# A change to a kernel

A Trainium2 kernel in raw Bass. Each change is traced through the code before it is run; then its result is given, and at the end why.

## The inputs

From the reference program:

~~~python
D_MODEL = 1024
BATCH = 1
SEQ = 512
DEPTH = 2
PLE_DIM = 256
MLA_HEADS = 8
MLA_NOPE = 64
MLA_ROPE = 32
MLA_V = 64
MLA_QK = MLA_NOPE + MLA_ROPE
MLA_Q_LORA = 384
MLA_KV_LORA = 128
ROPE_THETA = 10000.0
Q_BLOCK = 128
FNET_GROUPS = 4
GQA_Q_HEADS = 8
GQA_KV_HEADS = 2
GQA_GROUP = GQA_Q_HEADS // GQA_KV_HEADS
GQA_HEAD_DIM = 64
WINDOW = 128
WIN_BLOCK = 128
FFN_DIM = -(-8 * D_MODEL // (3 * 256)) * 256
RMS_EPS = 1e-6
IN_SPLITS = (MLA_Q_LORA, MLA_KV_LORA, MLA_ROPE,
             GQA_Q_HEADS * GQA_HEAD_DIM, GQA_KV_HEADS * GQA_HEAD_DIM, GQA_KV_HEADS * GQA_HEAD_DIM,
             D_MODEL, D_MODEL, D_MODEL)
IN_COLS = sum(IN_SPLITS)
HEAD_DIM = 64
A_HEADS = 8
B_HEADS = 4
DILATED_CONFIGS = ((128, 1), (512, 4), (2048, 16))
MAX_WINDOW = 2048
A_WIDTH = A_HEADS * HEAD_DIM
B_QK_WIDTH = B_HEADS * 2 * HEAD_DIM
B_V_WIDTH = B_HEADS * 2 * HEAD_DIM
ATTN_IN = 3 * A_WIDTH + 2 * B_QK_WIDTH + B_V_WIDTH
ATTN_OUT = A_WIDTH + B_V_WIDTH
LRU_WIDTH = D_MODEL
def setup_inputs(seed=0):
    out = dict(first_inputs(seed))
    for name, value in second_inputs(seed + 1).items():
        if name != "x":
            out[name + "_2"] = value
    return out
def setup_inputs(seed=0):
    import zlib
    import numpy as np
    out = dict(_drawn_inputs(seed))
    spreads = {}
    factors = {'mla_q_norm': 4.023,
     'gqa_sink': 5.316,
     'attn_norm_2': 6.695,
     'a_q_norm_2': 8.0,
     'a_k_norm_2': 8.0,
     'b_q_norm_2': 8.0,
     'b_k_norm_2': 8.0,
     'b_sub_norm_2': 8.0,
     'b_lam_q1_2': 7.848,
     'b_lam_k1_2': 8.0,
     'rec_norm_2': 8.0,
     'rec_conv_b_2': 5.307,
     'rec_gate_a_b_2': 58.297,
     'rec_gate_x_b_2': 56.971,
     'ffn_norm_2': 5.825,
     'ffn_conv_b_2': 8.0}
    for name, (base, spread) in spreads.items():
        noise = np.random.default_rng([zlib.crc32(name.encode()), seed]).standard_normal(out[name].shape)
        drawn = base * np.exp(spread * noise) if base else spread * noise
        out[name] = __import__('jax').numpy.asarray(drawn.astype(out[name].dtype))
    for name, factor in factors.items():
        out[name] = (out[name] * factor).astype(out[name].dtype)
    return out
~~~

## The kernel

This version passes the check below. Parts that the changes do not touch are left out, as marked.

~~~python
from contextlib import ExitStack
import numpy as np
import concourse.bass as bass
from concourse import mybir
P = 128
SEQ = 512
ST = SEQ // P
DM = 1024
DT = DM // P
LAYERS = 2
FFN1 = 2816
FT1 = FFN1 // P
# ... lines 13 to 46 left out
CHUNK_STEPS = 16
STEPS_QKV = 6 * CHUNK_STEPS
def by_step(*firsts):
    return {step: n for n, step in enumerate(firsts)}
QK_TURNED = {23: (0, 1), 24: (2, 3), 39: (4, 5), 41: (6, 7), 71: (8, 9), 72: (10, 11), 87: (12, 13), 89: (14, 15)}
SCORED = by_step(25, 28, 30, 33, 35, 38, 40, 43, 45, 48, 50, 53, 55, 58, 60, 63, 74, 76, 78, 81, 83, 86, 88, 91, 93, 95)
MAP_TURNED = {33: 0, 35: 1, 38: 2, 40: 3, 43: 4, 45: 5, 48: 6, 50: 7, 53: 8, 55: 9, 58: 10, 60: 11, 63: 12, 65: 13, 68: 14, 70: 15, 81: 16, 83: 17, 86: 18, 88: 19, 91: 20, 93: 21, 95: 22}
MULTIPLIED = {53: (0, 1, 2, 3), 55: (4, 5), 58: (6, 7), 60: (8, 9), 63: (10, 11), 65: (12,), 68: (13,), 70: (14,), 72: (15,)}
HEAD_DONE = by_step(53, 58, 63, 72)
SUMMED, SPREAD = by_step(57, 62, 67, 76), by_step(61, 66, 71, 79)
BIAS_MADE = {48: 0, 50: 1, 66: 2, 68: 3, 84: 4, 85: 5, 93: 6, 94: 7}
ALONE = 26
MULTIPLIED_ALONE = {26: (16, 17), 27: (18, 19), 29: (20, 21), 30: (22, 23), 31: (24, 25), 32: (26, 27), 34: (28, 29), 35: (30, 31)}
PAIR_DONE = {27: 0, 30: 1, 32: 2, 35: 3}
SLOTS = 4
SPLIT_BY_DVE = (11, 12, 14, 15)
BLOCKS = 8
# ... lines 64 to 69 stand in the diff
I32 = mybir.dt.int32
ALU = mybir.AluOpType
ACT = mybir.ActivationFunctionType
AXX = mybir.AxisListType.X
def column_plan():
    at, n = {}, 0
    names = []
    for l in range(LAYERS):
        names += [(f"norm_mix_pre{l}", DT), (f"mla_q_norm{l}", QT), (f"mla_kv_norm{l}", 1),
                  (f"norm_mix_post{l}", DT), (f"norm_ffn_pre{l}", DT), (f"norm_ffn_post{l}", DT),
                  (f"norm_ple{l}", DT), (f"gqa_sink{l}", GQA_H), (f"ffn_norm_2{l}", DT)]
        names += [(f"ffn_conv_w_2{l}_{k}", 2 * FT2) for k in range(3)] + [(f"ffn_conv_b_2{l}", 2 * FT2)]
    names += [("attn_norm_20", DT), ("a_q_norm_20", 1), ("a_k_norm_20", 1), ("b_q_norm_20", 1),
              ("b_k_norm_20", 1), ("b_sub_norm_20", 1), ("rec_norm_20", DT)]
    names += [(f"rec_conv_w_20_{k}", DT) for k in range(4)]
    names += [(f"{v}0", DT) for v in ("rec_conv_b_2", "rec_gate_a_b_2", "rec_gate_x_b_2", "rec_a_param_2")]
    for name, tiles in names:
# ... lines 87 to 152 left out
class Stage:
    def __init__(self, kind, reps, units, tiles, per, *, u0, t0, base, rb=None, width=0, where=None, src=None, dst=None,
                 gain=None, n=0, stat=False, y=None, gy=None, t=0, made=None, kt=0, first=False, last=False, op=0, mode=None,
                 heads=0, comps=1, out=None, l=0, proj=None, rope=None, qk=None, att=None, res=None, norm=None, taps=0, ahead=None, put_off=False, last_square=None):
# ... lines 157 to 161 left out
        self.first, self.last, self.op, self.mode, self.heads, self.comps = first, last, op, mode, heads, comps
        self.out, self.l, self.proj, self.rope, self.qk, self.att = out, l, proj, rope, qk, att
# ... lines 164 to 166 left out
        self.rows, self.second, self.last_square = None, None, last_square
# ... lines 168 to 185 left out
def plan():
# ... lines 187 to 189 left out
        st = Stage(kind, reps, units, tiles, dict(per), u0=at[0], t0=at[1], base=dict(count), **opt)
# ... lines 191 to 196 left out
    def norm(rb, width, where="now", ahead=None, last=None):
# ... lines 198 to 202 left out
        if last is not None:
            per |= {"others_summed": 1, "others_ready": 1}
        return add("norm", per=per, rb=rb, width=width, where=where, ahead=None if ahead is None else early(ahead), last_square=last)
# ... lines 206 to 220 left out
    def branch(kt, src, first, last, op=None, norms=(), reps=4, t=0):
        op, per = need(kt) if op is None else op, {"gate_ready": 2} | ({} if first else {"product_ready": 2})
# ... lines 223 to 225 left out
    def out_y(src, kt, y, op=None):
        n, op = -(-kt // BLOCKS), need(kt) if op is None else op
# ... lines 228 to 236 left out
    def attention(mode, groups, out, **opt):
# ... lines 238 to 242 left out
        per |= {"gqa": {"scores_read": n, "bias_ready": n, "sinks_negated": 1}, "mla": {"max_ready": n, "scores_hi_ready": 2 * n // ST, "scores_lo_ready": 2 * n // ST}}[mode]
        host.att = add("carried", per=per, mode=mode, heads=groups, out=out, **opt)
# ... lines 245 to 256 left out
    for l in range(LAYERS):
# ... lines 258 to 269 left out
        attention("gqa", GQA_H // 2, "OC", l=l, proj=pr, made=fb)
# ... lines 271 to 282 left out
        bm.att.qk, heads.att = heads, bm.att
# ... lines 284 to 314 left out
    v.att = banded()
# ... lines 316 to 338 left out
def build(nc, wall, wnyq, xin, pin, posi, posc, cols, consts, gmask, dft, dftc, dil, lamv, out_):
    with ExitStack() as ctx:
        KB = 1024
        base = [RING]
        def place(name, shape, dt=F32, at=None):
            size = int(np.prod(shape[1:])) * 4
            if at is None:
                at = base[0]
                base[0] += -(-size // 32) * 32
            assert at + size <= nc.sbuf_usable_end, name
            return nc.alloc_sbuf_tensor_at(name, shape, dt, offset=at)
        def sem(name):
            return ctx.enter_context(nc.semaphore(name))
        MX, NM = place("MX", [P, 8]), place("NM", [P, 8])
        X = place("X", [P, DT, SEQ])
        h_at = base[0]
        HH, HL = place("HH", [P, DT, SEQ], F32R), place("HL", [P, DT, SEQ], F32R)
        YH = place("YH", [P, DT, SEQ], at=h_at + 16 * KB)
        w_at = base[0]
        WRAW = place("WRAW", [P, SLOTS, BLOCKS * P])
        WLO = place("WLO", [P, SLOTS, BLOCKS * P], F32R, at=w_at)
        WHI = place("WHI", [P, SLOTS, BLOCKS * P], F32R)
        SG = place("SG", [P, 4, SEQ])
        SQ, TM = place("SQ", [P, 2, SEQ]), place("TM", [P, 2, SEQ])
        ACC = place("ACC", [P, SEQ])
        RBX = place("RBX", [P, SEQ])
# ... lines 365 to 370 stand in the diff
        base[0] += -base[0] % LINE
        o_at = base[0]
        TDH, TDL = place("TDH", [P, 2, FGROUP], F32R), place("TDL", [P, 2, FGROUP], F32R)
        COS, SIN = place("COS", [P, SEQ]), place("SIN", [P, SEQ])
        GD = place("GD", [P, ST, 3 * P])
        s_at = o_at + 18 * KB
        DIL = place("DIL", [P, 3, SEQ], at=o_at)
        U = place("U", [P, 4, SEQ + 4], at=o_at + 6 * KB)
        LAMV = place("LAMV", [P, 4, HD], at=o_at + 17 * KB)
        LS, LT = place("LS", [P, 2], at=o_at + 16 * KB + 64), place("LT", [P, 2], at=o_at + 16 * KB + 96)
        LE = place("LE", [P, 2], at=o_at + 16 * KB + 128)
        SUBG = place("SUBG", [P, 1], at=o_at + 16 * KB + 192)
        GQ = place("GQ", [P, 2], at=o_at + 16 * KB + 160)
        SGX = place("SGX", [P, 2, SEQ], at=o_at + 14 * KB)
        WNRAW = place("WNRAW", [P, DM], at=o_at + 14 * KB)
        LR = place("LR", [P, 6, DT], at=o_at + 16 * KB + 256)
        base[0] = nc.sbuf_usable_end
        def work(name, shape, at, dt=F32):
            return place(name, shape, dt, at=s_at + int(at * KB))
# ... lines 390 to 414 left out
        PLE2 = [work("PLE20", [P, SEQ], 88), work("PLE21", [P, SEQ], 90), work("PLE22", [P, SEQ], 100), place("PLE23", [P, SEQ], at=o_at + 14 * KB)]
        QKV, PT2 = work("QKV", [P, ST, 3 * DM], 0), work("PT2", [P, TURNED // 2, SEQ], 48)
        HQ, SGY = work("HQ", [P, 16, SEQ], 64), work("SGY", [P, 2, SEQ], 96)
        BT2, UB1 = place("BT2", [P, 4, SEQ], at=o_at + 6 * KB), place("UB1", [P, SEQ], at=o_at + 14 * KB)
# ... lines 419 to 431 left out
        ps = [ctx.enter_context(nc.psum_tensor(f"ps{b}", [P, SEQ], F32)) for b in range(8)]
# ... lines 433 to 443 left out
        cst = sem("cst")
        S = {}
# ... lines 446 to 449 left out
        for st in STEPS:
            for name in st.per:
                sig(name)
        def repeat(e, st, body, peel=0):
# ... lines 454 to 466 left out
        def spans(mode, t):
            if mode == "gqa":
# ... lines 469 to 492 left out
        def probs_at(st, q, c=None):
            k = q % ring(st)
            A, s = (SG, 2 * k) if k < 2 else ((SGY, TM)[k - 2] if st.mode == "banded" else SGX, 0)
            return A[:, s:s + 2, :] if c is None else A[:, s + c, :]
        def carried(st):
            return st.kind == "carried"
        def turned_at(st, n):
            if carried(st):
                return {"gqa": PTG, "mla": PT}[st.mode][:, n % 4, :]
# ... lines 502 to 518 left out
        def previous_turn():
            order, before = ([], []), {}
            for m in range(CHUNK_STEPS, STEPS_QKV):
# ... lines 522 to 528 left out
                if m in SUMMED:
                    order[0].append(("sum", SUMMED[m]))
# ... lines 531 to 569 left out
        def qk_chunk(m):
            c = m // CHUNK_STEPS
            return QK_CHUNKS.index(c) if c in QK_CHUNKS else None
# ... lines 573 to 582 left out
        def first_of(st):
            return st.made is not None and st.made.kind == "init"
# ... lines 585 to 594 left out
        def _(sp):
            for h, u in ((None, 0), (0, None), (1, None), (2, None), (None, 1), (3, None), (4, None), (None, 2), (None, 3)):
                if u is None:
# ... lines 598 to 615 left out
        def _(pe):
            def weights(u):
                if isinstance(u, int) and u == 0:
                    pe.wait_ge(first_lo, 1)
                else:
                    pe.wait_ge(wt_lo, u)
            def three(out_, w_at, x_hi, x_lo, first, last):
                pe.matmul(out_, WHI[w_at], x_hi, start=first, stop=False)
                pe.matmul(out_, WHI[w_at], x_lo, start=False, stop=False)
                return pe.matmul(out_, WLO[w_at], x_hi, start=False, stop=last)
            def tile(st, j, k, r, src, kt, k0=0, ready=None, start=True, stop=True):
                weights(st.unit(j, r))
                s = st.unit(j) % SLOTS
                if start:
                    pe.wait_ge(bank_free[st.bank(k)], st.use(k, r))
                hi, lo = src
                for i in range(kt):
                    if ready is not None:
                        pe.wait_ge(S["operand_ready"], ready + k0 + i + 1)
# ... lines 635 to 643 stand in the diff
                pe.wait_ge(S["square_added"], st.at("square_added", 0))
                for s in range(ST):
                    mm = pe.matmul(stat_ps[:, s:s + 1], ACC[:, s * P:(s + 1) * P], ONES[:, 0:1], start=True, stop=True)
                if st.last_square is not None:
                    mm.then_inc(S["others_summed"], 1)
                    for s in range(ST):
                        if s == 0:
                            pe.wait_ge(S["square_half_ready"], st.last_square.at("square_half_ready", 1))
                        if s == ST // 2:
                            pe.wait_ge(S["square_ready"], st.last_square.at("square_ready", DT))
                        mm = pe.matmul(turn_ps[0][:, s:s + 1], SQ[:, 1, s * P:(s + 1) * P], ONES[:, 0:1], start=True, stop=True)
                mm.then_inc(S["norm_summed"], 1)
            def norm_spread(st):
                if st.where == "columns":
                    return
                pe.wait_ge(S["factors_ready"], st.at("factors_ready", 1))
                for s in range(ST):
# ... lines 661 to 666 stand in the diff
                for pair_ in range(2):
                    for s in range(ST):
                        k = ROWS + pair_ * ST + s
                        pe.wait_ge(bank_free[st.bank(k)], st.use(k))
                        if pair_ == 0 and s == 0:
                            pe.wait_ge(S["dft_lo_ready"], st.made.at("dft_lo_ready", 1))
                        at = slice(s * P, (s + 1) * P)
                        for g in range(2):
                            o = ps[st.bank(k)][:, g * FGROUP:(g + 1) * FGROUP]
                            for c in range(2):
                                t = 4 * pair_ + 2 * g + c
                                if s == 0:
                                    pe.wait_ge(S["operand_ready"], st.op + t + 1)
                                pe.matmul(o, HH[:, t, at], TDH[:, c, :], start=c == 0, stop=False)
                                pe.matmul(o, HH[:, t, at], TDL[:, c, :], start=False, stop=False)
                                mm = pe.matmul(o, HL[:, t, at], TDH[:, c, :], start=False, stop=c == 1)
# ... lines 683 to 748 left out
            def cq_sums(st, att):
# ... lines 750 to 752 left out
                for x, at in ((ACC[:, :], 0), (SQ[:, 0, :], ST)):
                    for s in range(ST):
                        mm = pe.matmul(ps[4][:, at + s:at + s + 1], x[:, s * P:(s + 1) * P], ONES[:, 0:1], start=True, stop=True)
                mm.then_inc(S["cq_summed"], 1)
            def cq_spread(st):
                pe.wait_ge(S["cq_factors_ready"], st.at("cq_factors_ready", 1))
                for bank, at in ((5, 0), (4, ST)):
                    for s in range(ST):
                        mm = pe.transpose(ps[bank][:, s * P:(s + 1) * P], RC["Q"][:, at + s:at + s + 1].to_broadcast([P, P]), IDENT[:, :])
# ... lines 762 to 773 left out
            def proj(st):
                if st.made is None:
# ... lines 776 to 822 left out
            def score_operands(st, g, c, t):
                a, b = spans(st.mode, t)
                at, ks, rows = slice(t * P, (t + 1) * P), slice(a * P, b * P), half(c)
                if st.mode == "gqa":
# ... lines 827 to 829 left out
            def values(st, g, c, kt):
                if differential(st, g):
                    return QKV[:, kt, CHUNK_VB * SEQ + g * P:CHUNK_VB * SEQ + (g + 1) * P]
                if st.mode == "gqa":
# ... lines 834 to 838 left out
            def attention_ready(st):
                pe.wait_ge(S["factor_rows_ready"], st.at("factor_rows_ready", 0))
                if st.mode == "gqa":
# ... lines 842 to 981 left out
            def opening_slow(st):
# ... lines 983 to 998 left out
                        mm = part(st, 2, 2, pair["H"], i - LAG, i == LAG, i == DT + LAG - 1)
                mm.then_inc(unit_used, 1)
                if st.norm is not None:
                    norm_sum(st.norm)
                opened(st, 3)
                for i in range(DT):
                    if i == DT // 2 and st.norm is not None:
                        norm_spread(st.norm)
                    mm = part(st, 3, 3, pair["H"], i, i == 0, i == DT - 1)
                mm.then_inc(unit_used, 1)
            def opening_first(st):
                for i in range(DT + 5):
                    for j in range(3):
                        t = i - 2 * j
                        if t == 0:
                            opened(st, j)
# ... lines 1015 to 1020 stand in the diff
                            if t == DT:
                                mm.then_inc(unit_used, 1)
                norm_sum(st.norm)
                opened(st, 3)
                for i in range(DT):
                    if i == DT // 2:
                        norm_spread(st.norm)
                    mm = part(st, 3, 3, pair["H"], i, i == 0, i == DT - 1)
                mm.then_inc(unit_used, 1)
            def opening_fast(st):
                for j in range(2):
                    opened(st, j)
                for i in range(DT):
                    pe.wait_ge(S["operand_ready"], st.op + i + 1)
                    if i == DT // 2:
                        norm_sum(st.norm)
# ... lines 1037 to 1052 left out
            def qkv(st):
                att = st.att
                opening_rows(st)
                for m in range(CHUNK_STEPS, STEPS_QKV):
# ... lines 1057 to 1064 left out
                    if m in SUMMED:
                        out_sums(att, SUMMED[m])
# ... lines 1067 to 1170 left out
            def out_sums(st, h):
                turn_free(st, ("sum", h))
                pe.wait_ge(S["out_square_ready"], st.at("out_square_ready", h + 1))
                for s in range(ST):
                    mm = pe.matmul(ps[6][:, s:s + 1], ACC[:, s * P:(s + 1) * P], ONES[:, 0:1], start=True, stop=True)
                mm.then_inc(S["out_squares_summed"], 1)
            def out_spread(st, h):
                turn_free(st, ("spread", h))
                pe.wait_ge(S["out_factors_ready"], st.at("out_factors_ready", h + 1))
                for s in range(ST):
                    mm = pe.transpose(ps[6][:, s * P:(s + 1) * P], RC["Y"][:, h * ST + s:h * ST + s + 1].to_broadcast([P, P]), IDENT[:, :])
# ... lines 1182 to 1202 left out
            def recurrent(st):
                def gates(j, k0, n0):
                    weights(st.unit(j))
                    sl = st.unit(j) % SLOTS
                    for m in range(4):
                        pe.wait_ge(S["operand_ready"], st.at("operand_ready", n0 + m + 1))
                        for g in range(2):
                            k = k0 + 2 * m + g
                            pe.wait_ge(bank_free[st.bank(k)], st.use(k))
                            c = (g * 4 + m) * P
                            three(ps[st.bank(k)][:, :], (slice(None), sl, slice(c, c + P)), XRH[:, n0 + m, :], XRL[:, n0 + m, :],
                                  True, True).then_inc(S["part_multiplied"] if 2 * m + g < 7 else unit_used, 1)
                opening_fast(st)
                tile(st, 4, 4, 0, pair["H"], DT)
                gates(5, 5, 0)
                for j in range(6, 11):
                    tile(st, j, j + 7, 0, pair["H"], DT)
                gates(11, 18, 4)
# ... lines 1221 to 1231 left out
        def _(act):
            def split_early(n):
                s = n % SLOTS
                act.wait_ge(raw[s], 16 * (n // SLOTS + 1))
                act.activation(WHI[:, s, :], WRAW[:, s, :], ACT.Copy).then_inc(wt_hi, 1)
            def split_of(st, j, r=0):
# ... lines 1238 to 1241 left out
                if isinstance(r, int) and n + r * st.units in FOLDS:
                    f = FOLDS[n + r * st.units]
                    act.wait_ge(S["weights_folded"], 2 * f + 2)
                    act.activation(WHI[:, s, :], WF[:, f % FOLDED, :], ACT.Copy).then_inc(wt_hi, 1)
                    return
                act.wait_ge(raw[s], 16 * (n // SLOTS + 1) + r * (16 * (st.units // SLOTS)) if st.units % SLOTS == 0
                            else 16 * (n // SLOTS + 1))
                act.activation(WHI[:, s, :], WRAW[:, s, :], ACT.Copy).then_inc(wt_hi, 1)
            def square(st, src, i, r=0, done="square_ready", slot=None):
                if st.at("square_added", i - 1) > 0:
                    act.wait_ge(S["square_added"], st.at("square_added", i - 1, r))
                act.activation(SQ[:, i % 2 if slot is None else slot, :], src, ACT.Square)\
                   .then_inc(S[done] if isinstance(done, str) else done, 1)
            def init(st):
                act.dma_start(CONST[:, :], consts).then_inc(const_in, 16)
                act.dma_start(COLS[:, 0:DT], cols[:, 0:DT]).then_inc(gain_in, 16)
                act.dma_start(COLS[:, DT:N_COLS], cols[:, DT:N_COLS]).then_inc(ld, 16)
                act.wait_ge(cst, 3)
                act.activation(MX[:, :], MX[:, :], ACT.Copy)
                act.wait_ge(gain_in, 16)
            def turns(st):
                act.wait_ge(turn_in, 16 * TURN_LOADS)
                act.activation(TDH[:, :, :], TDRAW[:, :, :], ACT.Copy).then_inc(S["dft_hi_ready"], 1)
            def angles(st):
                act.wait_ge(S["table_stepped"], st.at("table_stepped", 3))
                for t in range(ST):
                    a, b = spans("gqa", t)
                    act.activation(GD[:, t, 0:(b - a) * P], POSF[:, a * P:b * P], ACT.Abs, bias=POSC[:, t:t + 1])\
                       .then_inc(S["table_looked_up"], 1)
                act.wait_ge(S["table_stepped"], st.at("table_stepped", 11))
                act.activation(SIN[:, :], ANG[:, :], ACT.Sin).then_inc(S["table_looked_up"], 1)
                act.activation(TURN[:, :], ANG[:, :], ACT.Abs).then_inc(S["table_looked_up"], 1)
            def cosines(st):
                act.wait_ge(S["table_stepped"], st.at("table_stepped", 12))
                act.activation(COS[0:MLA_QK, :], TURN[0:MLA_QK, :], ACT.Sin).then_inc(S["table_looked_up"], 1)
                act.activation(COS[MLA_QK:P, :], ANG[MLA_QK:P, :], ACT.Sin).then_inc(S["table_looked_up"], 1)
            def kept(st, i):
                act.wait_ge(S["operand_ready"], st.at("operand_ready", i + 1))
                if st.stat:
                    square(st, update_ps[i % 3][:, :], i)
                act.activation(X[:, i, :], update_ps[i % 3][:, :], ACT.Copy).then_inc(S["residual_kept"], 1)
            def operand(st):
                src, (hi, lo) = source[st.src], pair[st.dst]
                if st.made is not None and st.made.kind == "proj":
                    for k in range(4):
                        act.wait_ge(bank_free[st.made.bank(k)], st.made.use(k) + 1)
                for i in range(st.n):
# ... lines 1289 to 1296 left out
                    act.activation(hi[:, t, :], x, ACT.Copy, **scale).then_inc(S["operand_hi_ready"], 1)
# ... lines 1298 to 1301 left out
                    if i == 0 and st.late_copy is not None:
# ... lines 1303 to 1311 left out
            def norm(st):
                if st.ahead is not None:
# ... lines 1314 to 1317 left out
                act.activation(RB[st.rb][:, :], stat_ps[:, :], ACT.Copy).then_inc(S["factor_rows_ready"], 1)
            def fourier(st):
# ... lines 1320 to 1324 left out
                for k in range(2 * ST):
# ... lines 1326 to 1329 left out
                    act.activation(PG[:, 1, s, 2 * pair_:2 * pair_ + 2, :], ps[st.bank(k)][:, :].rearrange("p (g n) -> p g n", g=2),
                                   ACT.Copy, scale=RC["X"][:, s:s + 1]).then_inc(bank_free[st.bank(k)], 1)
                act.wait_ge(S["nyquist_loaded"], st.at("nyquist_loaded", 48))
                act.activation(WN[:, :], WNRAW[:, :], ACT.Copy).then_inc(S["nyquist_hi_ready"], 1)
                for i in range(2 * FGROUPS):
                    k = COLS_EVEN + i
                    act.wait_ge(S["tokens_transformed"], st.at("tokens_transformed", i + 1))
                    act.activation(by_frequency(OBH[:, i, :]), by_parity(ps[st.bank(k)][:, 0:UH]), ACT.Copy).then_inc(S["operand_hi_ready"], 1)
                k = NYQUIST
                act.wait_ge(S["tokens_transformed"], st.at("tokens_transformed", 9))
                for at in (0, 64):
                    act.activation(by_frequency(NY[at:at + FGROUPS, :]), by_parity(ps[st.bank(k)][0:FGROUPS, 0:UH]), ACT.Copy)\
                       .then_inc(S["nyquist_hi_ready"], 1)
            def fourier_branch(st):
                att = st.att
                for q in range(att.heads * ST + DEPTH + 1):
# ... lines 1346 to 1357 left out
                    elif n < DT:
# ... lines 1359 to 1361 left out
                            act.wait_ge(bank_free[st.bank(k - 7)], st.use(k - 7) + 1)
                        act.activation(TM[:, n % 2, 0:UH], ps[st.bank(k)][:, 0:UH], ACT.Copy, scale=0.5).then_inc(bank_free[st.bank(k)], 1)
                heads_hi(att, unit_used, st.unit(2 * DT - 1) + 1)
                act.wait_ge(wt_lo, FOLD_UNITS[DT * st.l + DT - 1])
                for k, bank in ((0, 5), (1, 4)):
                    act.wait_ge(S["cq_spread"], st.cq.at("cq_spread", k + 1))
                    act.activation((RBQ, RBK)[k][:, :], ps[bank][:, :], ACT.Copy).then_inc(S["cq_rows_ready"], 1)
            def cq_square(st, i):
                act.wait_ge(bank_free[st.proj.bank(i)], st.proj.use(i) + 1)
                act.wait_ge(S["factor_rows_ready"], st.at("factor_rows_ready", 0))
                if i == QT:
                    act.wait_ge(S["cq_square_added"], st.at("cq_square_added", 1))
                dst = ACC[:, :] if i == 0 else SQ[:, (i - 1) % 2, :]
                act.activation(dst, CQ[:, i, :], ACT.Square).then_inc(S["cq_square_ready"], 1)
            def heads_hi(att, done, at):
                act.wait_ge(done, at)
                for g in range(att.heads):
# ... lines 1379 to 1384 stand in the diff
            def branch_mla(st):
                att = st.att
                for q in range(att.heads * ST + DEPTH + 1):
                    r, part_ = divmod(q, 3)
                    if q < att.heads * ST:
                        if 4 + q < 2 * MLA_H:
                            score_hi(att, 4 + q)
                        exponentials(att, q)
                    if DEPTH <= q < att.heads * ST + DEPTH:
                        turned_copies(att, q - DEPTH)
                    if r >= DT - 2:
                        continue
                    if part_ == 0:
                        split_of(st, 2 * r)
                    if part_ == 1:
                        act.wait_ge(bank_free[st.bank(2 * r)], st.use(2 * r) + 1)
                        act.activation(GT[:, :], GT[:, :], ACT.Tanh, scale=0.5).then_inc(S["gate_ready"], 1)
# ... lines 1402 to 1404 left out
            def branch(st):
                def body(r):
                    for j in range(4):
                        if j % 2 == 0:
                            act.wait_ge(bank_free[st.bank(j)], st.use(j, r) + 1)
                            act.activation(SG[:, j // 2, :], SG[:, j // 2, :], ACT.Sigmoid).then_inc(S["gate_ready"], 1)
                        elif st.last:
                            act.wait_ge(S["product_ready"], st.at("product_ready", 1 + j // 2, r))
                            act.activation(tile_of(r * 2 + j // 2, MGH), tile_of(r * 2 + j // 2, MG), ACT.Copy)\
# ... lines 1414 to 1416 left out
            def proj(st):
                for j in range(11):
                    act.wait_ge(unit_used, st.unit(j))
                    split_of(st, j)
                    if st.tables is not None:
# ... lines 1422 to 1428 left out
                act.activation(VR[:, :, :], ps[st.bank(11)][:, :].rearrange("p (a c) -> p a c", a=ST), ACT.Copy)\
                   .then_inc(bank_free[st.bank(11)], 1)
            def score_hi(st, n):
# ... lines 1432 to 1440 left out
                hi, _, x = score_halves(n)
                act.activation(hi, x, ACT.Copy).then_inc(S["scores_hi_ready"], 1)
            def mla_heads(st):
# ... lines 1444 to 1449 left out
                for t in range(ST):
# ... lines 1451 to 1460 left out
                    act.activation(VA[:, t, :], ps[st.bank(k)][:, :], ACT.Copy, scale=RC["Q"][:, ST + t:ST + t + 1])\
                       .then_inc(bank_free[st.bank(k)], 1)
            def rope(st):
                act.wait_ge(S["rope_keys_doubled"], st.at("rope_keys_doubled", 1))
                src = KRAW[MLA_NOPE:P, :].rearrange("p (o s) -> p o s", o=1).to_broadcast([P - MLA_NOPE, MLA_H, SEQ])
                act.activation(KA[MLA_NOPE:P, :, :], src, ACT.Copy).then_inc(S["rope_keys_spread"], 1)
            def exponentials(st, q):
# ... lines 1468 to 1474 left out
                for c in range(2):
                    p = probs_at(st, q, c)
                    x, w_, scale = {"mla": (score_bank(st, q, c), w, MLA_QK ** -0.5), "gqa": (p, w + 1, 1.0)}.get(mode, (p, w, 1.0))
# ... lines 1478 to 1482 left out
            def turned_copy(st, q, c):
# ... lines 1484 to 1489 left out
                act.activation(turned_at(st, n)[:, 0:(b - a) * P], turn_bank(st, n)[:, 0:(b - a) * P], ACT.Copy).then_inc(S["turned_copied"], 1)
            def out_y(st):
                n = st.units // 4
                def body(r):
                    if st.rows is not None and r == 1:
                        ple_in(st.rows)
                    for j in range(st.units):
                        k = j // n
                        act.wait_ge(unit_used, st.unit(j if j % n == n - 1 else j - 1, r) + 1)
                        if j % n == n - 1:
                            act.wait_ge(S["square_added"], st.at("square_added", k - 1, r))
                            act.activation(SQ[:, k % 2, :], ps[st.bank(k)][:, :], ACT.Square).then_inc(S["square_ready"], 1)
                            act.activation(tile_of(r * 4 + k, source[st.y]), ps[st.bank(k)][:, :], ACT.Copy).then_inc(bank_free[st.bank(k)], 1)
                        split_of(st, j, r)
                repeat(act, st, body, 1)
            def residual(st):
                n = st.units // 4
                def body(r):
                    for j in range(st.units):
                        k = j // n
                        if j % n == n - 1 and st.gain:
# ... lines 1511 to 1513 left out
                            act.activation(tile_of(t, HH), tile_of(t, X), ACT.Copy, scale=col(st.gain, t)).then_inc(S["operand_hi_ready"], 1)
# ... lines 1515 to 1518 left out
                        if j % n == n - 1 and STEPS[-1].made is st:
# ... lines 1520 to 1522 left out
            def swiglu(st):
                def body(r):
# ... lines 1525 to 1527 left out
                    for j in range(4):
# ... lines 1529 to 1531 left out
                        else:
                            act.wait_ge(S["product_ready"], st.at("product_ready", 1 + j // 2, r))
                            act.activation(tile_of(r * 2 + j // 2, F1H), TM[:, j // 2, :], ACT.Copy).then_inc(S["operand_hi_ready"], 1)
# ... lines 1535 to 1540 left out
            def ple_in(st):
                act.wait_ge(S["ple_loaded"], st.made.at("ple_loaded", 16))
                for t in range(2):
                    act.activation(POH[:, t, :], PT_IN[:, t, :], ACT.Copy).then_inc(S["operand_hi_ready"], 1)
# ... lines 1545 to 1548 left out
            def ple_copy(st, m):
# ... lines 1550 to 1553 left out
                act.activation(ple_at(st.t + m), ps[st.bank(m)][:, :], ACT.Copy).then_inc(bank_free[st.bank(m)], 1)
            def ple(st):
                def gate(n):
# ... lines 1557 to 1563 left out
                    act.activation(SG[:, n % 4, :], ps[st.bank(n)][:, :], ACT.Sigmoid).then_inc(bank_free[st.bank(n)], 1)
                    split_of(st, n)
                    product_square(n)
                def last_gate(n):
                    early_, late = slice(0, SEQ // 2), slice(SEQ // 2, SEQ)
                    act.activation(SG[:, n % 4, early_], ps[st.bank(n)][:, early_], ACT.Sigmoid).then_inc(S["gate_half_ready"], 1)
                    act.activation(SG[:, n % 4, late], ps[st.bank(n)][:, late], ACT.Sigmoid).then_inc(bank_free[st.bank(n)], 1)
# ... lines 1571 to 1588 left out
            def qkv(st):
# ... lines 1590 to 1593 left out
                for m in range(CHUNK_STEPS - ST + 1, STEPS_QKV + 1):
# ... lines 1595 to 1602 left out
                    if j % 4 == 3 and qk_chunk(m - 2) is not None:
                        act.wait_ge(bank_free[st.bank(j - 3 + s)], st.use(j - 3 + s) + 1)
                        head_square(att, qk_chunk(m - 2), s)
# ... lines 1606 to 1613 left out
                for k in range(ALONE, 32 + 4):
# ... lines 1615 to 1620 left out
                    if k in PAIR_DONE:
                        g = DIFF_H + PAIR_DONE[k]
                        act.wait_ge(S["pair_multiplied"], att.at("pair_multiplied", 4 * g + 4))
                        act.activation(O2H[:, out_tile(g), :], out_bank(att, g)[:, :], ACT.Copy).then_inc(S["operand_hi_ready"], 1)
            def rows_copy(st, c, s):
# ... lines 1626 to 1630 left out
                act.activation(QKV[:, s, c * SEQ:(c + 1) * SEQ], ps[st.bank(k)][:, :], ACT.Copy, scale=RC["X"][:, s:s + 1]).then_inc(bank_free[st.bank(k)], 1)
# ... lines 1632 to 1636 left out
            def placed_copy(st, i):
                f = QK_TILES[i]
                act.wait_ge(S["qk_turned"], st.at("qk_turned", i + 1))
                act.activation(HQ[:, placed_at(f), :], tile_bank(i)[:, :], ACT.Copy, scale=GQ[:, f // 8:f // 8 + 1]).then_inc(S["qk_placed"], 1)
# ... lines 1641 to 1645 left out
            def out_hi(st, h):
                act.wait_ge(S["out_scaled"], st.at("out_scaled", h + 1))
                act.activation(O2H[:, out_tile(h), :], UB[h % 2][:, :], ACT.Copy).then_inc(S["operand_hi_ready"], 1)
# ... lines 1649 to 1651 left out
            def conv_ffn(st):
                def body(r):
                    for j in range(4):
# ... lines 1655 to 1660 left out
                        else:
                            act.wait_ge(S["product_ready"], st.at("product_ready", 1 + j // 2, r))
                            act.activation(tile_of(r * 2 + j // 2, F2H), SG[:, j, :], ACT.Copy).then_inc(S["operand_hi_ready"], 1)
                repeat(act, st, body, 1)
            def recurrent(st):
# ... lines 1666 to 1670 left out
                def conv_hi(t):
                    act.wait_ge(S["conv_tap_added"], st.at("conv_tap_added", 3 * t + 3))
                    act.activation(XRH[:, t, :], XR[:, t, :], ACT.Copy).then_inc(S["operand_hi_ready"], 1)
                def gates(j, k0, n0, ms=range(4)):
                    for m in ms:
                        for g in range(2):
                            k = k0 + 2 * m + g
                            if 2 * m + g < 7:
                                act.wait_ge(S["part_multiplied"], st.at("part_multiplied", n0 // 4 * 7 + 2 * m + g + 1))
                            else:
                                act.wait_ge(unit_used, st.unit(j) + 1)
                            act.activation((RT, IT)[g][:, n0 + m, :], ps[st.bank(k)][:, :], ACT.Tanh, scale=0.5,
                                           bias=LR[:, 4 + g, n0 + m:n0 + m + 1]).then_inc(bank_free[st.bank(k)], 1)
# ... lines 1684 to 1703 left out
                def out_hi(n):
                    act.wait_ge(S["product_ready"], st.at("product_ready", n + 1))
                    act.activation(ROH[:, n, :], gate_at(n), ACT.Copy).then_inc(S["operand_hi_ready"], 1)
# ... lines 1707 to 1712 left out
                act.wait_ge(S["decay_stepped"], st.at("decay_stepped", 0))
                gates(5, 5, 0)
                split_of(st, 5)
                decay(0)
                decay(1)
                conv_begun(4)
                decay(2)
                conv_hi(4)
                split_of(st, 6)
                conv_begun(5)
                decay(3)
                conv_hi(5)
                split_of(st, 7)
                conv_begun(6)
                conv_hi(6)
                split_of(st, 8)
# ... lines 1729 to 1736 stand in the diff
                decay(4)
                split_of(st, 12)
                decay(5)
                decay(6)
                split_of(st, 13)
                decay(7)
                roots(4)
                split_of(st, 14)
                gelu(0)
                for n in range(1, DT):
                    gelu(n)
                    if n == 1:
                        split_of(st, 15)
                    out_hi(n - 1)
                    if n in (3, 5):
                        split_of(st, 16 + n // 5)
# ... lines 1753 to 1763 left out
        def _(dve):
            def init(st):
                dve.memset(ONES[:, :], 1.0).then_inc(cst, 1)
                dve.memset(NEGH[:, :], -0.5).then_inc(cst, 1)
                dve.memset(MX[:, :], 0.0).then_inc(cst, 1)
# ... lines 1769 to 1795 left out
            def cosines(st):
                dve.wait_ge(S["table_looked_up"], st.at("table_looked_up", ST + 2))
                dve.tensor_scalar(TURN[:, :], TURN[:, :], -1.0, float(np.float32(np.pi / 2)), ALU.mult, ALU.add).then_inc(S["table_stepped"], 1)
                for t in range(ST):
                    a, b = spans("gqa", t)
# ... lines 1801 to 1834 left out
            def norm(st):
                if st.last_square is not None:
# ... lines 1837 to 1852 left out
            def remainder(st, dst, src, k, r, gain=None):
                hi, lo = dst
                dve.wait_ge(S["operand_hi_ready"], st.at("operand_hi_ready", k, r))
                if gain is None:
# ... lines 1857 to 1972 left out
            def scaled(st, k, r, dst, src=None, rb=None, const=None):
                src = ps[st.bank(k)][:, :] if src is None else src
                rb = RBX[:, :] if rb is None else rb
                if const is None:
# ... lines 1977 to 1996 left out
            def proj(st):
# ... lines 1998 to 2001 left out
                for k in range(len(dst)):
                    fold_of(st, k)
                    if st.tables is not None:
# ... lines 2005 to 2064 left out
            def scores_read(st, q):
# ... lines 2066 to 2069 left out
                for c in range(2):
                    n = 2 * q + c
                    m = MX[:, s + c:s + c + 1]
# ... lines 2073 to 2076 left out
                    if mode == "gqa":
# ... lines 2078 to 2086 left out
                nm, m2 = NM[:, s:s + 2], MX[:, s:s + 2]
                if mode == "gqa":
# ... lines 2089 to 2119 left out
            def out_y(st):
                n = st.units // 4
                def body(r):
                    if st.rows is not None and r == 1:
# ... lines 2124 to 2216 left out
            def qkv(st):
                att = st.att
                weights_lo(st, 2)
                for m in range(CHUNK_STEPS - 1, STEPS_QKV):
# ... lines 2221 to 2224 left out
                    if m in SUMMED:
                        out_mean(att, SUMMED[m])
# ... lines 2227 to 2236 left out
                    if j % 4 == 3 and qk_chunk(m - 3) is not None:
                        head_sum(att, qk_chunk(m - 3), s)
                    j, s = divmod(m - 6, ST)
                    if j % 4 == 3 and qk_chunk(m - 6) is not None:
                        normed(att, qk_chunk(m - 6), s)
# ... lines 2242 to 2272 left out
            def normed(st, c, s):
                dve.wait_ge(S["qk_factors_ready"], st.at("qk_factors_ready", 2 * c + s // 2 + 1))
                v = normed_at(4 * c, s, 4).rearrange("p (a c) -> p a c", c=HD)
                f = FQ[:, head_sums(4 * c, s)].rearrange("p (a o) -> p a o", o=1).to_broadcast([P, 8, HD])
# ... lines 2277 to 2306 left out
            def conv_ffn(st):
                dve.wait_ge(S["factor_rows_ready"], st.at("factor_rows_ready", 0))
                dve.wait_ge(S["zeros_set"], st.at("zeros_set", 0))
                def body(r):
                    for j in range(4):
# ... lines 2312 to 2315 left out
                        conv(st, j, r, conv_ps[j][:, :], lambda m: col(f"ffn_conv_w_2{st.l}_{m}", c), 3)
# ... lines 2317 to 2322 left out
            def recurrent(st):
# ... lines 2324 to 2336 left out
                def gate_in(n):
                    j, k = ((4, 4), (10, 17), (12, 26), (13, 27), (14, 28), (15, 29), (16, 30), (17, 31))[n]
                    dve.wait_ge(unit_used, st.unit(j) + 1)
                    if n > 5:
                        dve.wait_ge(S["operand_ready"], st.at("operand_ready", DT + n - 3))
                    scaled(st, k, 0, gate_at(n))
# ... lines 2343 to 2349 left out
                    dve.scalar_tensor_tensor(RT[:, n, :], SQ[:, n % 2, :], 1.0, RT[:, n, :], ALU.add, ALU.mult).then_inc(S["decay_rest_ready"], 1)
                def scan(n):
                    dve.wait_ge(S["root_ready"], st.at("root_ready", n + 1))
                    dve.wait_ge(S["gated_input_ready"], st.at("gated_input_ready", n + 1))
                    dve.tensor_tensor(IT[:, n, :], IT[:, n, :], RT[:, n, :], ALU.mult).then_inc(S["scan_input_ready"], 1)
                    dve.wait_ge(S["scan_input_ready"], st.at("scan_input_ready", n + 1))
                    dve.tensor_tensor_scan(RT[:, n, :], DECAY[:, n, :], IT[:, n, :], 0.0, ALU.mult, ALU.add).then_inc(S["scan_done"], 1)
                def product(n):
                    dve.wait_ge(S["scan_done"], st.at("scan_done", n + 1))
                    dve.wait_ge(S["gate_ready"], st.at("gate_ready", n + 1))
                    dve.tensor_tensor(gate_at(n), gate_at(n), RT[:, n, :], ALU.mult).then_inc(S["product_ready"], 1)
                def out_lo(n):
                    remainder(st, (ROH[:, n, :], ROL[:, n, :]), gate_at(n), DT + n + 1, 0)
                dve.wait_ge(S["factor_rows_ready"], st.at("factor_rows_ready", 0))
                dve.wait_ge(S["zeros_set"], st.at("zeros_set", 0))
                for t in range(4):
                    channel(t)
# ... lines 2367 to 2374 stand in the diff
                channel(4)
                rest(1)
                conv_of(4)
                rest(2)
                channel(5)
                conv_lo(4)
                conv_of(5)
                rest(3)
                channel(6)
                conv_lo(5)
                conv_of(6)
# ... lines 2386 to 2393 stand in the diff
                for k in range(4, DT):
                    gated(k)
                rest(4)
                weights_lo(st, 12)
                rest(5)
                gate_in(2)
                rest(6)
                rest(7)
                gate_in(3)
                for k in range(4, DT):
                    scan(k)
                    if k == 5:
                        weights_lo(st, 14)
                weights_lo(st, 15)
                gate_in(4)
                for k in range(DT):
                    if 3 < k < DT - 1:
                        gate_in(k + 1)
# ... lines 2412 to 2423 left out
        def _(pool):
# ... lines 2425 to 2435 left out
            def init(st):
                pool.wait_ge(cst, 3)
# ... lines 2438 to 2468 left out
            def norm(st):
# ... lines 2470 to 2475 left out
                if st.ahead is not None:
                    remainder_early(st.ahead)
            def bias_tile(st, h, t):
                slope = -float(np.float32(2.0 ** (-8.0 * (h + 1) / GQA_H)))
                w = (spans("gqa", t)[1] - spans("gqa", t)[0]) * P
# ... lines 2481 to 2525 left out
                    if q < st.units:
                        remainder_of(st, q)
                pool.wait_ge(S["cq_mean_ready"], st.cq.at("cq_mean_ready", 2))
                pool.tensor_tensor(RC["Q"][:, 0:2 * ST], VAR[:, 0:2 * ST], NEGH[:, 0:2 * ST], ALU.pow).then_inc(S["cq_factors_ready"], 1)
            def branch_mla(st):
                att = st.att
                for q in range(att.heads * ST + DEPTH + 1):
                    r, part_ = divmod(q, 3)
                    if 1 <= q <= att.heads * ST:
                        probs_scaled(att, q - 1)
                    if r < DT - 2 and part_ != 1:
                        remainder_of(st, 2 * r + part_ // 2)
            def qkv(st):
                att = st.att
                for h in range(DIFF_H):
                    bias_of(att, DIL_H + h)
# ... lines 2542 to 2553 stand in the diff
                        remainder_early(att.ahead)
                    probs_scaled(att, k)
            def head_factors(st, c, half_):
                pool.wait_ge(S["qk_means_ready"], st.at("qk_means_ready", 2 * c + half_ + 1))
                at = head_sums(4 * c, 2 * half_, 2)
                pool.tensor_tensor(FQ[:, at], VQ[:, at], NEGH[:, :], ALU.pow).then_inc(S["qk_factors_ready"], 1)
            def out_factors(st, h):
                pool.wait_ge(S["out_mean_ready"], st.at("out_mean_ready", h + 1))
                at = slice(h * ST, (h + 1) * ST)
                pool.tensor_tensor(RC["Y"][:, at], VAR[:, at], NEGH[:, 0:ST], ALU.pow).then_inc(S["out_factors_ready"], 1)
            does = dict(init=init, fourier=fourier, operand=operand, norm=norm, qkv=qkv, fourier_branch=fourier_branch, branch_mla=branch_mla)
            for st in STEPS:
                if st.kind in does:
                    does[st.kind](st)
                elif st.units:
                    units(st)
def packed_weights(inputs):
# ... lines 2571 to 2594 left out
def packed_columns(inputs):
    cols = np.zeros((P, N_COLS), np.float32)
    for name, c in COL.items():
        tap = None
        if name.count("conv_w"):
            name, tap = name.rsplit("_", 1)
        a = inputs[name[:-1]][int(name[-1])]
        if tap is not None:
# ... lines 2603 to 2655 left out
~~~

## The check

Each version is built for the chip and then run in the instruction-level simulator with its race detector on. The run must end, and the outputs must be finite and agree with the reference within bounds. A version can fail by a data race, a semaphore race, a deadlock, NaN or inf, wrong values, a read of memory that it has not written, or a refusal by the build. The simulator fills memory that was never written with NaN and refuses most reads of bytes that still belong to an earlier tile.

## Change 1, to the kernel above

~~~diff
--- before.py
+++ after.py
@@ -64,6 +64,8 @@
 AHEAD = 3
 BANKS = 4
 LAG = 3
+WARM = 7
+UNREAD = 0
 LINE = 128
 F32 = mybir.dt.float32
 F32R = mybir.dt.float32r
@@ -365,6 +367,7 @@
         CONST, ONES = place("CONST", [P, P + MLA_QK + 1]), place("ONES", [P, 1])
         IDENT, ROT, INVF = CONST[:, 0:P], CONST[:, P:P + MLA_QK], CONST[:, P + MLA_QK:P + MLA_QK + 1]
         NEGH, VAR = place("NEGH", [P, 16]), place("VAR", [P, 16])
+        SIGT = place("SIGT", [P, 1])
         COLS = place("COLS", [P, N_COLS])
         RC = {k: place(f"RC{k}", [P, 16]) for k in "XYQK"}
         SM, RS, NS = (place(n, [P, 8]) for n in ("SM", "RS", "NS"))
@@ -635,9 +638,16 @@
                     mm = three(ps[st.bank(k)][:, :], (slice(None), s, slice(i * P, i * P + P)), hi[:, k0 + i, :],
                                lo[:, k0 + i, :], start and i == 0, stop and i == kt - 1)
                 mm.then_inc(unit_used, 1)
+            def keep_busy(bank, n):
+                for _ in range(n):
+                    pe.matmul(ps[bank][:, :], ONES[:, 0:1].to_broadcast([P, P]), ONES[:, 0:1].to_broadcast([P, SEQ]), start=True, stop=True)
             def norm(st):
                 norm_sum(st)
+                if st.last_square is not None:
+                    keep_busy(UNREAD, 1)
                 norm_spread(st)
+                if st.last_square is not None:
+                    keep_busy(UNREAD, 2)
             def norm_sum(st):
                 if st.at("factor_rows_ready", 0) > 0:
                     pe.wait_ge(S["factor_rows_ready"], st.at("factor_rows_ready", 0))
@@ -661,6 +671,8 @@
                     mm = pe.transpose(stat_ps[:, s * P:(s + 1) * P], RC[st.rb][:, s:s + 1].to_broadcast([P, P]), IDENT[:, :])
                 mm.then_inc(S["factors_spread"], 1)
             def init(st):
+                pe.wait_ge(cst, 1)
+                keep_busy(3, WARM)
                 pe.wait_ge(const_in, 16)
                 pe.wait_ge(cst, 3)
             def fourier(st):
@@ -1015,6 +1027,8 @@
                         if 0 <= t < DT:
                             pe.wait_ge(S["operand_hi_ready"], st.op_hi + t + 1)
                             high(st, j, t)
+                        if j == 0 and 1 <= i <= 3:
+                            keep_busy(3, 1)
                         if 1 <= t <= DT:
                             pe.wait_ge(S["operand_ready"], st.op + t)
                             mm = low(st, j, t - 1)
@@ -1379,6 +1393,8 @@
                     if g < att.heads - 1:
                         act.wait_ge(bank_free[att.made.heads_bank()], att.made.heads_use(g) + 1)
                     else:
+                        if att.mode == "gqa":
+                            act.activation(SIGT[:, :], ONES[:, :], ACT.Sigmoid)
                         act.wait_ge(S["pair_multiplied"], att.at("pair_multiplied", 4 * g + 4))
                     x = raw_heads(att, g) if g < att.heads - 1 else out_bank(att, g)[:, :]
                     act.activation(pair[att.out][0][:, g, :], x, ACT.Copy).then_inc(S["operand_hi_ready"], 1)
@@ -1729,8 +1745,9 @@
                 conv_begun(7)
                 roots(0)
                 conv_hi(7)
+                gates(11, 18, 4, range(1))
                 split_of(st, 9)
-                gates(11, 18, 4, range(2))
+                gates(11, 18, 4, range(1, 2))
                 split_of(st, 10)
                 gates(11, 18, 4, range(2, 4))
                 split_of(st, 11)
@@ -2367,8 +2384,8 @@
                     if t:
                         conv_lo(t - 1)
                     conv_of(t)
+                gate_in(0)
                 conv_lo(3)
-                gate_in(0)
                 for k in range(4):
                     gated(k)
                 rest(0)
@@ -2386,8 +2403,8 @@
                 channel(7)
                 conv_lo(6)
                 conv_of(7)
+                gate_in(1)
                 conv_lo(7)
-                gate_in(1)
                 for k in range(4):
                     scan(k)
                 weights_lo(st, 11)
@@ -2542,12 +2559,12 @@
                 for m in range(CHUNK_STEPS - 1, STEPS_QKV):
                     if m - 2 in SCORED:
                         probs_scaled(att, SCORED[m - 2])
+                    if m % 2 == 0 and m % CHUNK_STEPS < 4 and qk_chunk(m - CHUNK_STEPS) is not None:
+                        head_factors(att, qk_chunk(m - CHUNK_STEPS), m % CHUNK_STEPS // 2)
+                    if m in SUMMED:
+                        out_factors(att, SUMMED[m])
                     if m in BIAS_MADE:
                         bias_of(att, BIAS_MADE[m])
-                    if m in SUMMED:
-                        out_factors(att, SUMMED[m])
-                    if m % 2 == 0 and m % CHUNK_STEPS < 4 and qk_chunk(m - CHUNK_STEPS) is not None:
-                        head_factors(att, qk_chunk(m - CHUNK_STEPS), m % CHUNK_STEPS // 2)
                 for k in range(ALONE - 1, 32):
                     if k == 30:
                         pool.wait_ge(wt_lo, att.ahead - 1)
~~~

### Trace

1. Hunks in order.
 - Constants `WARM = 7`, `UNREAD = 0`.
 - A new SBUF tensor `SIGT` [P,1] between VAR and COLS.
 - PE `keep_busy` writes a whole bank from broadcast `ONES`. The standalone `norm` with `last_square` calls it once before and twice after `norm_spread`, on `ps[0]`.
 - PE `init` waits `cst` 1 and writes `ps[3]` seven times.
 - `opening_first` writes `ps[3]` once at each of i = 1, 2, 3.
 - ACT `heads_hi`, gqa mode, last group: a Sigmoid of ONES into SIGT.
 - ACT `recurrent`: part m = 0 of `gates(11, 18, 4)` moves ahead of `split_of(st, 9)`.
 - DVE `recurrent`: `gate_in(0)` moves before `conv_lo(3)`, and `gate_in(1)` before `conv_lo(7)`.
 - Pool `qkv`: the order per step becomes head factors, out factors, bias.

2. Space, in bytes.
 - Large tensors before `o_at`: X 16K, HH/HL 32K, WRAW and WHI 32K, SG 8K, SQ/TM 8K, ACC and RBX 4K. That is 102400.
 - Small ones: MX/NM 64, CONST 900 padded to 928, ONES 32, NEGH/VAR 128, RC 256, SM/RS/NS 96, and COLS.
 - COLS with FT2 = 24: 2·(60+192)+85 = 589 columns, 2356 padded to 2368. The small sum is 3872.
 - Total 106272 + RING; with SIGT 106304. `base[0] += -base[0] % LINE` rounds both to 106368, RING aside, when RING is a multiple of 128, so `o_at` does not move.
 - The highest printed `work` ends at 18K+102K = 122880 past it, or 229248. 224 KiB is 229376. A RING of 96 modulo 128 would move `o_at` by 128; at 224 the end is then 229504, past that.
 - RING and some placements are left out; on the printed figures nothing overflows.

3. Operands of `keep_busy`. The stationary operand is `ONES[:, 0:1].to_broadcast([P, P])`. A stride-zero fp32 operand already feeds PE in `pe.transpose(..., RC[...].to_broadcast([P, P]), IDENT)`. The moving operand is 512 columns of fp32 and the output is 512 fp32, one bank, within the Trainium skill's PSUM limit of one bank per matmul. Partitions come from dim 0, and a zero element step lies along the row. Each matmul has start and stop set, so it adds to nothing stale, and clearing has-written bits reaches only its own bank. No illegality is visible.

4. Is ONES written before PE's warm-up reads it? DVE issues `memset(ONES).then_inc(cst, 1)` first, then NEGH and MX with one increment each. All three come from one FIFO engine, so `cst >= 1` can be met first only by the ONES memset. The later wait at 3 remains. No write to ONES besides this memset is printed.

5. Bank 3 at the start. Nothing earlier in the kernel fills a bank for ACT or DVE to read, so seven writes meet no reader. In `opening_first` the dummies run at i = 1..3, with j = 0 at t = 1..3 and j = 1 begun at i = 2. Do these hit an open group? Tiles 0, 1, 2 are open; the fourth, `part(st, 3, 3, ...)`, starts only after the loop, with start at i == 0. The first tile finishes at t = DT = 8, so no result is being read at i = 3. The body of `st.bank` is left out; with `BANKS = 4` and the first stage, tile 3 on bank 3 is the consistent reading. The next start then overwrites the dummy.

6. Bank 0 in `norm`. Could ACT or DVE still be reading it? `norm_sum` on this path waits `square_half_ready` and `square_ready` through DT of the last-square stage. The printed ple reads of gate banks are ACT sigmoids, followed on ACT by the product squares, with `last_gate` splitting the last in two. ScalarE is FIFO, so the last square follows every earlier ACT read of a gate bank. `ple_copy` is on ACT too. The sums themselves are in `stat_ps` and `turn_ps[0]`, whose definitions are left out. The hard-coded sum banks visible elsewhere are 4 and 6, outside the four rotating banks. After `norm_spread`, the next writer of bank 0 is PE itself with a start. No unordered reader shows.

7. SIGT. ACT passed `wait_ge(cst, 3)` in init, so ONES is readable. Nobody reads SIGT. The second layer's write follows the first on the same FIFO engine, separated by many waits. The following Copy does not depend on the Sigmoid value, and the Trainium skill says Copy is in every table set.

8. Does gates m = 0 before `split_of(st, 9)` deadlock? It waits `part_multiplied` 8 and 9, which come from PE's unit 11, after tiles 6..10. What does `split_of(9)` split? In `proj`, ACT waits `unit_used >= st.unit(j)` and then calls `split_of(st, j)`. With SLOTS = 4 and AHEAD = 3 that fills unit j+3, in the slot unit j-1 left. The existing `gates(5, 5, 0)` before `split_of(st, 5)` agrees with this, as it could not end if `split_of(st, j)` split unit j itself. So unit 11 comes from `split_of(8)`, earlier on ACT, and `split_of(9)` feeds unit 12, which PE needs only after unit 11.

9. The rest of that wait. PE part m = 0 needs `operand_ready` 5, which is `conv_lo(4)`; its `conv_hi(4)` precedes on ACT. With four banks, k = 18 and 19 reuse the banks of k = 14 and 15 (channels 5 and 6), consumed before. DVE's explicit low halves are j = 11, 12, 14, 15, thus units from 14 on; unit 11 does not depend on them. ACT then takes m = 1, `split_of(10)`, m = 2 and 3: the `part_multiplied` and `bank_free` increments keep their order.

10. `gate_in(0)` early: it waits `unit_used >= unit(4)+1`. PE runs `tile(st, 4, 4, ...)` before `gates(5, ...)`, so it does not need `conv_lo(3)`. `gate_in(1)` waits for unit 10, which PE runs before the `gates(11)` part that needs `conv_lo(7)`. No cycle. Could `gate_at` overlap what `conv_lo` touches? PE reads XRL after `conv_lo`, and gate values live until `product`, so the old order would have clashed too on such an overlap. RBX was waited on at the stage's head through `factor_rows_ready`.

11. Pool order. SUMMED (57, 62, 67, 76) and BIAS_MADE share no step. Head factors need m % 16 in (0, 2). QK_TURNED points to chunks 0, 1, 3, 4, so of 48, 50 and 66 only 66 (m-16 = 50, chunk 3) really changes. Could DVE's means at 66 wait on bias 2? Score 63 is the last before 74, and Pool's `probs_scaled(SCORED[63])` at step 65 already preceded bias 2, so that score cannot need it. Bias 2 serves scores from 83 on. The moved wait closes no cycle, and FQ is written under its own semaphore.

12. Weighing. No fault follows from a printed line. The riskiest new access is the unguarded write of `ps[0]` in `norm`; `pe.wait_ge(S["square_ready"], st.last_square.at("square_ready", DT))` orders it after ACT's reads. The residual risk lies in unseen bank maps and RING. The forecast is that the version passes.

Verdict before the run: it passes the check (chance of passing: 86 in 100).

### Result

The version passed the check. It also gave the right result on a Trainium2 chip.

## Why change 1 passed

A near version failed with a data race:

~~~text
RaceCondition: Single-core race (core 0)
READ(MX_49) without proper synchronization with prior op WRITE(MX_49) which is Activation instruction #4, but this READ is only synchronized with Activation instructions through #0.
Prior Instruction I-11844 : ACT Activation wait:S[cst]>=3 out=[dt.float32@MX_49_set:[[8, 128], [1, 8]]] in=[dt.float32@MX_49_set:[[8, 128], [1, 8]], 0, 1, 0] func=ActivationFunctionType.Copy 
Current Instruction I-11845 : ACT Activation out=[dt.float32@SIGT_67_set:[[1, 128], [1, 1]]] in=[dt.float32@MX_49_set:[[8, 128], [1, 1]], 0, 1, 0] func=ActivationFunctionType.Copy 
~~~

From that version to this one:

~~~diff
--- before.py
+++ after.py
@@ -1273,5 +1273,4 @@
                 act.wait_ge(cst, 3)
                 act.activation(MX[:, :], MX[:, :], ACT.Copy)
-                act.activation(SIGT[:, :], MX[:, 0:1], ACT.Copy)
                 act.wait_ge(gain_in, 16)
             def turns(st):
@@ -1396,5 +1395,5 @@
                     else:
                         if att.mode == "gqa":
-                            act.activation(SIGT[:, :], SIGT[:, :], ACT.Sigmoid)
+                            act.activation(SIGT[:, :], ONES[:, :], ACT.Sigmoid)
                         act.wait_ge(S["pair_multiplied"], att.at("pair_multiplied", 4 * g + 4))
                     x = raw_heads(att, g) if g < att.heads - 1 else out_bank(att, g)[:, :]
~~~

The riskiest line is `act.activation(SIGT[:, :], ONES[:, :], ACT.Sigmoid)`, because a new ACT read needs a wait on whoever wrote its bytes. ONES comes from DVE: `dve.memset(ONES[:, :], 1.0).then_inc(cst, 1)`. ACT passed `act.wait_ge(cst, 3)` in `init`, and three DVE memsets make up that count, so the write is ordered before the read. No printed line reads SIGT.

The near version filled SIGT with `act.activation(SIGT[:, :], MX[:, 0:1], ACT.Copy)`. It stood directly after `act.activation(MX[:, :], MX[:, :], ACT.Copy)`, which writes MX and increments nothing. I-11844 is that write and I-11845 the read. Both are on ACT, and the message counts the read as synchronized only "through #0" while the writer is #4. So the rule, from the message, is that program order on ACT does not order a read after a write; a wait or an explicit drain must. The Trainium skill's VectorE page says likewise that a same-engine read-after-write is unsafe without a semaphore. This version drops the copy and reads ONES, whose writer is waited for.

The PE warm-up reads ONES after `pe.wait_ge(cst, 1)`, and the ONES memset is DVE's first increment of `cst`.

The trace in hindsight. The forecast was right. Step 7 decided it: `wait_ge(cst, 3)` covers ONES, and nobody reads SIGT. Step 4 does the same for PE.

Step 5 is false at "Tiles 0, 1, 2 are open": with `t = i - 2 * j`, tile 2 opens at i = 4, so at i = 1..3 only tile 0 and, from i = 2, tile 1 are open. Its conclusion stands.

The bytes of step 2 recount, but RING and FT2 rest on left-out lines, and the limit is `nc.sbuf_usable_end`. Steps 5 and 6 assume the bank map; steps 8 and 9 infer the `split_of` offset, and step 11 the chunk list. The pass settles space, the bank writes, the gate order and the Pool order for the checker; the chip gave the right result.

To carry over. When an added activation only needs some operand to read, check that the operand's last writer, or a later compute instruction of its engine, carries a semaphore increment which the reading engine has waited for, or that an explicit drain stands between the two on one engine; an earlier write on the same ACT queue does not by itself count as ordered.
